# A change to a kernel

A Trainium2 kernel in Tile. Each change is traced through the code before it is run; then its result is given, and at the end why.

## The inputs

From the reference program:

~~~python
D_MODEL = 1024
BATCH = 1
SEQ = 256
DEPTH = 2
HEAD_DIM = 64
ATT_HEADS = D_MODEL // HEAD_DIM
ATT_WIDTH = ATT_HEADS * HEAD_DIM
ROT_DIM = HEAD_DIM // 4
ROPE_THETA = 500000.0
DILATED_PATTERNS = ((128, 1), (512, 4), (2048, 16))
MAX_REACH = 2048
Q_BLOCK = 128
SSM_WIDTH = D_MODEL // 2
SSM_GROUP = 16
SSM_GROUPS = SSM_WIDTH // SSM_GROUP
SSM_STATE = 64
POOL_WIDTH = 2 * D_MODEL
POOL_WINDOWS = (2, 4, 8, 16)
POOL_GROUP = POOL_WIDTH // len(POOL_WINDOWS)
EVEN_IN = 4 * ATT_WIDTH + 2 * SSM_WIDTH
EVEN_OUT = ATT_WIDTH + SSM_WIDTH
ODD_IN = 2 * POOL_WIDTH
N_EVEN = (DEPTH + 1) // 2
N_ODD = DEPTH // 2
RMS_EPS = 1e-6
RET_HEAD_DIM = 128
RET_WIDTH = D_MODEL // 2
RET_HEADS = RET_WIDTH // RET_HEAD_DIM
HGRN_HEAD_DIM = 128
HGRN_WIDTH = D_MODEL - RET_WIDTH
HGRN_HEADS = HGRN_WIDTH // HGRN_HEAD_DIM
MIX_WIDTH = RET_WIDTH + HGRN_WIDTH
IN_WIDTHS = [RET_WIDTH] * 4 + [HGRN_WIDTH] * 5
IN_COLS = sum(IN_WIDTHS)
RET_CHUNK = 128
HGRN_CHUNK = 64
ROPE_BASE = 10000.0
def setup_inputs(seed=0):
    out = dict(first_inputs(seed))
    for name, value in second_inputs(seed + 1).items():
        if name != "x":
            out[name + "_2"] = value
    return out
def setup_inputs(seed=0):
    import zlib
    import numpy as np
    out = dict(_drawn_inputs(seed))
    spreads = {}
    factors = {'ssm_a_re': 8.0,
     'ssm_glu_b': 5.917,
     'norm1_g_2': 2.822,
     'ret_norm_g_2': 6.363,
     'hgrn_norm_g_2': 6.573,
     'lower_bounds_2': 8.0,
     'norm2_g_2': 4.292,
     'final_norm_g_2': 2.832}
    for name, (base, spread) in spreads.items():
        noise = np.random.default_rng([zlib.crc32(name.encode()), seed]).standard_normal(out[name].shape)
        drawn = base * np.exp(spread * noise) if base else spread * noise
        out[name] = __import__('jax').numpy.asarray(drawn.astype(out[name].dtype))
    for name, factor in factors.items():
        out[name] = (out[name] * factor).astype(out[name].dtype)
    return out
~~~

## The kernel

This version passes the check below. Parts that the changes do not touch are left out, as marked.

~~~python
import math
from contextlib import ExitStack
import numpy as np
import concourse.bass as bass
import concourse.tile as tile
from concourse import mybir
from concourse._compat import with_exitstack
F32 = mybir.dt.float32
F32R = mybir.dt.float32r
BF16 = mybir.dt.bfloat16
I32 = mybir.dt.int32
U8 = mybir.dt.uint8
AF = mybir.ActivationFunctionType
OP = mybir.AluOpType
MAGIC = 12582912.0
EPS = 1e-6
D = 1024
T = 256
LEVELS = (1, 2, 4, 8, 16, 32, 64)
class Space:
    def __init__(self, *sizes):
        self.sizes = sizes
        self.log = []
        self.plan = None
        self.hook = None
        self.at = 0
    def event(self, *e):
        self.log.append(e)
    def take(self, n, region):
        k = self.at
        self.at += 1
        self.event("take", k, n, region)
        return k, (self.plan[0][k] if self.plan else 0)
    def give(self, k):
        self.event("give", k)
        if self.hook:
            self.hook()
    def place(self, order=(), size_of=None):
# ... lines 39 to 56 left out
        for r, size in enumerate(self.sizes):
            live, boxes = [], [(-1, -1, 0, 0)] + (gaps if r else [])
            for k, (t, n, reg) in take.items():
                if reg != r:
                    continue
                live = [x for x in live if x[2] > t]
                at = 0
                for a, b, _ in sorted(live):
                    if a - at >= n:
                        break
                    at = max(at, b)
                assert at + n <= size, ("no space", r, at + n)
                live.append((at, at + n, end.get(k, last)))
                addr[k] = at
                boxes.append((t, end.get(k, last), at, at + n))
            B.append(np.array(boxes, dtype=np.int64))
        waddr, when = {}, {}
        nxt = 0
        def room(r, n, t, d, grid):
            size = self.sizes[r]
            busy = sorted((x[2], x[3]) for x in B[r][(B[r][:, 0] < d) & (B[r][:, 1] > t)])
            spots = [size - n] + [a - n for a, _ in reversed(busy)]
            if grid:
                spots = list(range(size - n, -1, -BLOCK)) + (spots if grid == 1 else [])
            for a in spots:
                if 0 <= a <= size - n and not any(x < a + n and a < y for x, y in busy):
                    return a
            return None
        for t in range(last):
            while nxt < len(order):
                w = order[nxt]
                n, d = size_of(w), done[w]
                for r in range(len(self.sizes)):
                    spot = room(r, n, t, d, GRID.get(w[0], 0))
                    if spot is not None:
                        break
                else:
                    assert used[w] > t, ("weight does not fit", w)
                    break
                waddr[w] = (r, spot)
                when.setdefault(t, []).append(w)
                B[r] = np.vstack([B[r], [[t, d, spot, spot + n]]])
                nxt += 1
        return addr, waddr, when
class Buf:
    def __init__(self, space, region, ap, shape, dt):
        self.space, self.base = space, ap
        self.n = int(np.prod(shape))
        self.k, self.a = space.take(self.n, region)
        self.set(shape, dt)
    def set(self, shape, dt):
        self.ap = view(self.base[:, self.a:self.a + self.n], shape, dt)
    def __getitem__(self, k):
        return self.ap[k]
    def free(self):
        self.space.give(self.k)
def view(ap, shape, dt):
    if dt is not F32 and dt is not F32R:
        ap = ap.bitcast(dt)
    if len(shape) > 1:
        names = "abcdefg"[:len(shape)]
        ap = ap.rearrange("p (%s) -> p %s" % (" ".join(names), " ".join(names)),
                          **{k: s for k, s in zip(names[1:], shape[1:])})
    return ap
TUNE = dict(ssm=0.8, h0=0.55, h1=1.0, pr=0, pl=0, hg=2.0, rs=0.3, ro=1.0, pre=3)
KM = 2
BLOCK = 2048
GRID = dict(w_gate_2=2, w_up_2=2, w_down_2=2, w_out_2=2, even_w_in=1, even_w_out=1, odd_w_in=1, odd_w_out=1, w_in_2=1)
SLAB = 32 * 1024
RSLAB = 14 * 1024 + 512
@with_exitstack
def tile_net(ctx, tc, A, out, phases, space, rspace):
    nc = tc.nc
    const = ctx.enter_context(tc.tile_pool(name="const", bufs=1))
    rpool = ctx.enter_context(tc.tile_pool(name="rpool", bufs=1))
    small = ctx.enter_context(tc.tile_pool(name="small", bufs=4))
    psum = ctx.enter_context(tc.tile_pool(name="psum", bufs=4, space=bass.MemoryType.PSUM))
    slab = const.tile([128, SLAB], F32, name="slab")
    second = [None, 0]
    ring = []
    def second_is(dt):
        if dt is F32R and second[1] is not dt:
            second[:] = [rpool.tile([128, RSLAB], F32R, tag="second", name="rslab"), dt]
            ring[:] = [[Buf(rspace, 0, second[0], [512], F32R) for _ in range(4)] for _ in range(2)]
        elif dt is F32:
            for b in sum(ring, []):
                b.free()
            second[:] = [rpool.tile([128, RSLAB], F32, tag="second", name="mslab"), dt]
            space.event("open")
            pump()
    def act(shape, dt=F32):
        if dt is F32R:
            return Buf(rspace, 0, second[0], shape, dt)
        if second[1] is F32:
            return Buf(space, 1, second[0], shape, dt)
        return Buf(space, 0, slab, shape, dt)
    def mm():
        return psum.tile([128, 512], F32, tag="mm", name="mm", bufs=4)
    def ax():
        return psum.tile([128, 512], F32, tag="ax", name="ax", bufs=4)
    held = []
    def work(shape, dt=F32):
        b = act(shape, dt)
        held.append(b)
        return b.ap
    W = {}
    def w_src(item):
        name, idx, lay, r0, r1, c0, c1 = item
        a = A[name]
        if lay == "pack":
            return a
        for k in idx:
            a = a[k]
        if lay == "pk":
            return a.rearrange("(p k) f -> p k f", p=128)[:, r0:r1, c0:c1]
        if lay == "kp":
            return a.rearrange("(k p) f -> p k f", p=128)[:, r0:r1, c0:c1]
        return a.rearrange("g (k p) f -> p g k f", p=128)[:, r0:r1]
    def pump():
        if space.plan is None:
            return
        _, waddr, when = space.plan
        for t in sorted(when):
            if t >= len(space.log):
                break
            for item in when.pop(t):
                src = w_src(item)
                shape = list(src.shape[1:])
                n = int(np.prod(shape))
                r, a = waddr[item]
                W[item] = view((second[0] if r else slab)[:, a:a + n], shape, F32)
                nc.sync.dma_start(W[item], src)
    space.hook = pump
    def weight(item):
        space.event("use", item)
        if space.plan is None:
            src = w_src(item)
            shape = list(src.shape[1:])
            return view(slab[:, 0:int(np.prod(shape))], shape, F32)
        pump()
        return W[item]
    def done(item):
        space.event("done", item)
        pump()
    def pack(name, w=None):
        w = weight(pack_item(name)) if w is None else w
        r, at = {}, 0
        for nm, shape in PACKS[name][0]:
            n = int(np.prod(shape))
            r[nm] = view(w[:, at:at + n], list(shape), F32)
            at += n
        return r
    bg = []
    def strand(g, rate):
        bg.append([g, rate, 0.0])
    def tick():
        for b in list(bg):
            b[2] += b[1]
            while b[2] >= 1.0:
                b[2] -= 1.0
                try:
                    next(b[0])
                except StopIteration:
                    bg.remove(b)
                    break
    def drain(*gs):
        while bg:
            tick()
        for g in gs:
            for _ in g:
                pass
    cnt = [0]
    pre = []
    def presplit(ph):
        if ph not in phases:
            return
        item = FIRST[ph]
        w = weight(halves(item)[0])
        for j in range(TUNE["pre"]):
            pre.append(split_(w[:, j, :]))
    def split(w):
        if pre:
            return pre.pop(0)
        if TUNE["pr"]:
            with tc.high_priority(TUNE["pr"]):
                return split_(w)
        return split_(w)
    def split_(w):
        n = w.shape[-1]
        hi, lo = (r[cnt[0] % 4].ap for r in ring)
        nc.scalar.activation(hi, w, AF.Copy)
        cnt[0] += 1
        e = nc.gpsimd if TUNE["pl"] and cnt[0] % TUNE["pl"] == 0 else nc.vector
        e.tensor_tensor(lo, w, hi, op=OP.subtract)
        return hi, lo
    def proj_tok(w, ks, xs, ps, first, last):
        for j, k in enumerate(ks):
            hi, lo = split(w[:, j, :])
            for i in range(2):
                s = slice(i * 128, i * 128 + 128)
                st, sp = first and j == 0, last and j == len(ks) - 1
                nc.tensor.matmul(ps[i], lhsT=xs[0][:, k, s], rhs=hi, start=st, stop=False)
                nc.tensor.matmul(ps[i], lhsT=xs[1][:, k, s], rhs=hi, start=False, stop=False)
                nc.tensor.matmul(ps[i], lhsT=xs[0][:, k, s], rhs=lo, start=False, stop=sp)
            tick()
    def proj_T(w, ks, xs, ps, first=True, last=True):
        for j, k in enumerate(ks):
            hi, lo = split(w[:, j, :])
            for c in range(4):
                o = ps[c // 2].rearrange("p (a t) -> p a t", a=2)[:, c % 2, :]
                s = slice(c * 128, c * 128 + 128)
                st = first and j == 0 and c % 2 == 0
                sp = last and j == len(ks) - 1
                nc.tensor.matmul(o, lhsT=hi[:, s], rhs=xs[0][:, k, :], start=st, stop=False, skip_group_check=True)
                nc.tensor.matmul(o, lhsT=hi[:, s], rhs=xs[1][:, k, :], start=False, stop=False, skip_group_check=True)
                nc.tensor.matmul(o, lhsT=lo[:, s], rhs=xs[0][:, k, :], start=False, stop=sp, skip_group_check=True)
            tick()
    def halves(item):
        name, idx, lay, r0, r1, c0, c1 = item
        m = (r0 + r1) // 2
        return [(name, idx, lay, r0, m, c0, c1), (name, idx, lay, m, r1, c0, c1)]
    def dense_tok(item, xs):
        ps = [mm(), mm()]
        for n, h in enumerate(halves(item)):
            proj_tok(weight(h), range(h[3], h[4]), xs, ps, n == 0, n == 1)
            done(h)
        return ps
    def dense_T(item, xs, ps):
        for n, h in enumerate(halves(item)):
            proj_T(weight(h), range(h[3], h[4]), xs, ps, n == 0, n == 1)
            done(h)
        return ps
    def dense_rows(item, xs, k0, ps, first, last):
        two = halves(item)
        w = [weight(h) for h in two]
        def part(n, j, hf):
            proj_tok(w[n][:, j:j + 1, hf * 512:hf * 512 + 512], [k0 + 2 * n + j], xs, [ps[0][hf], ps[1][hf]],
                     first and n == 0 and j == 0, last and n == 1 and j == 1)
        if last:
            for m in range(8):
                part(m // 2 % 2, m % 2, m // 4)
            for h in two:
                done(h)
        else:
            for m in range(8):
                part(m // 4, m // 2 % 2, m % 2)
                if m % 4 == 3:
                    done(two[m // 4])
    def sink(n):
        return small.tile([128, n], BF16, tag="sink", name="sink", bufs=1)
    def rstd_from(ss, n, width):
        v = small.tile([128, n], F32, tag=f"rv{n}", name="rv")
        nc.vector.tensor_scalar(v, ss, 1.0 / width, EPS, op0=OP.mult, op1=OP.add)
        r = small.tile([128, n], F32, tag=f"rr{n}", name="rr")
        nc.gpsimd.tensor_tensor(r, v, mhalf[:, 0:1].to_broadcast([128, n]), op=OP.pow)
        return r
    stats = []
    def rstd_of(ss):
        v = small.tile([128, 2], F32, tag="rv2", name="rv")
        nc.vector.scalar_tensor_tensor(v, ss[:, 0:2], EPS, ss[:, 2:4], op0=OP.add, op1=OP.add)
        r = small.tile([128, 2], F32, tag="rr2", name="rr")
        nc.gpsimd.tensor_tensor(r, v, mhalf[:, 0:1].to_broadcast([128, 2]), op=OP.pow)
        return r
    def square(acc, d, dve=False):
        if dve:
            nc.vector.scalar_tensor_tensor(sink(512), d, 1.0 / D, d, op0=OP.mult, op1=OP.mult, accum_out=acc)
        else:
            nc.scalar.activation(sink(512), d, AF.Square, scale=1.0 / 32, accum_out=acc)
    def x_piece(i, h, dve=False):
        if not stats:
            stats.append(small.tile([128, 4], F32, tag="xss", name="xss"))
        square(stats[0][:, 2 * h + i:2 * h + i + 1], xr[:, i, 512 * h:512 * h + 512], dve)
    def x_stats():
        if not stats:
            for h in range(2):
                for i in range(2):
                    x_piece(i, h, i == 1)
        return rstd_of(stats.pop())
    def x_add(i, h, y):
        s = slice(512 * h, 512 * h + 512)
        nc.vector.tensor_tensor(xr[:, i, s], xr[:, i, s], y, op=OP.add)
        x_piece(i, h)
    def diag(r):
        dg = [small.tile([128, 128], F32, tag="diag", name="diag", bufs=2) for _ in range(2)]
        for i in range(2):
            nc.vector.tensor_scalar(dg[i], ident, r[:, i:i + 1], None, op0=OP.mult)
        return dg
    def turned(gain, dg):
        hi = act([8, 256], F32R)
        lo = act([8, 256], F32R)
        for g in range(4):
            p = ax().rearrange("p (a t) -> p a t", a=2)
            for a in range(2):
                k = 2 * g + a
                for i in range(2):
                    nc.tensor.matmul(p[:, a, i * 128:i * 128 + 128], lhsT=xr[:, i, 128 * k:128 * k + 128], rhs=dg[i],
                                     start=True, stop=True, skip_group_check=True)
            for a in range(2):
                k = 2 * g + a
                nc.scalar.activation(hi[:, k, :], p[:, a, :], AF.Copy, scale=gain[:, k:k + 1])
                nc.vector.scalar_tensor_tensor(lo[:, k, :], p[:, a, :], gain[:, k:k + 1], hi[:, k, :],
                                               op0=OP.mult, op1=OP.subtract)
        return hi, lo
    def norm_T(gain):
        return turned(gain, diag(x_stats()))
    def raw_T(gain):
        xs = turned(gain, (ident, ident))
        return xs, x_stats()
    def silu2(outp, ps, shape):
        b = act([512])
        t = b.ap
        tv = t if len(shape) == 1 else t.rearrange("p (a b) -> p a b", a=shape[0])
        nc.scalar.activation(tv, ps, AF.Tanh, scale=0.5)
        nc.vector.scalar_tensor_tensor(outp, tv, 1.0, ps, op0=OP.add, op1=OP.mult)
        b.free()
    def post_add(ps, row):
        ss = small.tile([128, 4], F32, tag="yss", name="yss")
        t = work([4, 512])
        for h in range(2):
            for i in range(2):
# ... lines 377 to 381 left out
        for h in range(2):
            for i in range(2):
                s = slice(512 * h, 512 * h + 512)
                nc.vector.scalar_tensor_tensor(xr[:, i, s], t[:, 2 * h + i], r[:, i:i + 1], xr[:, i, s],
                                               op0=OP.mult, op1=OP.add)
                x_piece(i, h)
    xr = const.tile([128, 2, D], F32, name="xr")
    nc.sync.dma_start(xr, A["x"][0].rearrange("(i p) d -> p i d", p=128))
    ident = const.tile([128, 128], F32, name="ident")
    nc.gpsimd.dma_start(ident, A["ident"])
    gtile = const.tile([128, PACKS["pG"][1]], F32, name="gtile")
    gains = pack("pG", gtile)
    ones = const.tile([128, 128], F32, name="ones")
    nc.gpsimd.memset(ones, 1.0)
    mhalf = const.tile([128, 1], F32, name="mhalf")
    nc.vector.memset(mhalf, -0.5)
    def phase_A():
        V, G, S = nc.vector, nc.gpsimd, nc.scalar
# ... lines 400 to 405 left out
        def s16():
            return work([16])
        def vexp(x):
            y, n, r, u, o = s16(), s16(), s16(), s16(), s16()
# ... lines 410 to 424 left out
        V.tensor_tensor(th, aim, dt, op=OP.mult)
        V.tensor_scalar(n, th, 1.0 / (2 * math.pi), MAGIC, op0=OP.mult, op1=OP.add)
        V.tensor_scalar(n, n, MAGIC, None, op0=OP.subtract)
# ... lines 428 to 433 left out
        phi, ph, pl = s16(), s16(), s16()
# ... lines 435 to 437 left out
        V.tensor_scalar(ph, phi, big, big, op0=OP.add, op1=OP.subtract)
        V.tensor_tensor(pl, phi, ph, op=OP.subtract)
        V.tensor_tensor(t0, are, dt, op=OP.mult)
        rho = vexp(t0)
        def sincos(so, co, f, tmp):
            S.activation(so, f, AF.Sin, scale=6.2831845)
            S.activation(tmp, f, AF.Abs)
            S.activation(co, tmp, AF.Sin, scale=-6.2831845, bias=hpi[:, 0:1])
        hpi = work([1])
        V.memset(hpi, math.pi / 2)
        def chunk(col):
            return ("even_w_in", (0,), "kp", 0, 8, col, col + 512)
# ... lines 450 to 456 left out
            def table1(ct):
                f0, f1 = act([4, 256]), act([4, 256])
                for jj in range(4):
                    S.activation(f0[:, jj], trow, AF.Copy, scale=ph[:, 4 * ct + jj:4 * ct + jj + 1])
                V.tensor_scalar(f1.ap, f0.ap, MAGIC, MAGIC, op0=OP.add, op1=OP.subtract)
                f0v, f1v = (x.ap.rearrange("p a t -> p (a t)") for x in (f0, f1))
                G.tensor_tensor(f0v, f0v, f1v, op=OP.subtract)
                G.tensor_tensor(f1.ap, trow[:, None, :].to_broadcast([128, 4, 256]),
                                pl[:, 4 * ct:4 * ct + 4, None].to_broadcast([128, 4, 256]), op=OP.mult)
                G.tensor_tensor(f0v, f0v, f1v, op=OP.add)
                tab[ct] = (f0, f1)
            def table2(ct):
                f0, f1 = tab[ct]
                f0v, f1v = (x.ap.rearrange("p a t -> p (a t)") for x in (f0, f1))
                V.tensor_scalar(f1.ap, f0.ap, MAGIC, MAGIC, op0=OP.add, op1=OP.subtract)
                G.tensor_tensor(f0v, f0v, f1v, op=OP.subtract)
            def table3(ct):
                f0, f1 = tab[ct]
                sn, cs = act([4, 256]), act([4, 256])
                sincos(sn.ap, cs.ap, f0.ap, f1.ap)
                f0.free()
                f1.free()
                bp = act([2, 4, 128])
                for m, b in enumerate((b_re, b_im)):
                    G.tensor_tensor(bp[:, m].rearrange("p j (h n) -> p (j h) n", h=2),
                                    b[:, ct, :][:, None, :].to_broadcast([128, 8, 64]),
                                    bmask[:, :, None].to_broadcast([128, 8, 64]), op=OP.mult)
                tab[ct] = (sn, cs, bp)
            def rot(ct, jj):
                sn, cs, _ = tab[ct]
                return (x[:, jj][:, None, :].to_broadcast([128, 2, 256]) for x in (cs, sn))
            def enter(ct, jj):
                pb = ax().rearrange("p (a t) -> p a t", a=2)
                for m in range(2):
                    nc.tensor.matmul(pb[:, m, :], lhsT=tab[ct][2][:, m, jj], rhs=uT[:, ct, :], start=True, stop=True,
                                     skip_group_check=True)
                cb, sb = rot(ct, jj)
                ra, rb = act([2, 256]), act([2, 256])
                V.tensor_tensor(ra.ap, pb, cb, op=OP.mult)
                V.tensor_tensor(rb.ap, pb, sb, op=OP.mult)
                G.tensor_tensor(ra[:, 0], ra[:, 0], rb[:, 1], op=OP.add)
                G.tensor_tensor(ra[:, 1], ra[:, 1], rb[:, 0], op=OP.subtract)
                pend[ct, jj] = (ra, rb)
# ... lines 500 to 619 left out
        def qk_chunk(c, isq, dst):
            col = (0 if isq else 1024) + 512 * c
            ps = dense_tok(chunk(col), xs)
            for i in range(2):
# ... lines 624 to 629 left out
                t = [small.tile([128, 8, 8], F32, tag=f"rp{m}", name=f"rp{m}", bufs=2) for m in range(4)]
# ... lines 631 to 641 left out
        def v_chunk(c, dst):
            col = 2048 + 512 * c
            ps = dense_tok(chunk(col), xs)
            for i in range(2):
                S.activation(dst[:, i], ps[i], AF.Copy, scale=0.5)
        def gT_chunk(col, dst):
            ps = dense_T(chunk(col), xs, [mm(), mm()])
            for a in range(2):
                silu2(dst[:, 2 * a:2 * a + 2, :], ps[a].rearrange("p (a t) -> p a t", a=2), [2])
        def heads(qT, kT, vt, sgT, mo):
            nb = k2["nbias"]
            sc, tr = {}, {}
            def scores(ct, hh):
# ... lines 655 to 657 left out
                st = small.tile([128, 6], F32, tag="hst", name="hst")
# ... lines 659 to 674 left out
            def turn(ct, hh):
                pt = ax()
                s = sc.pop((ct, hh))
                for m in range(3):
                    nc.tensor.transpose(pt[:, 128 * m:128 * m + 128], s[:, 128 * m:128 * m + 128], ident)
                s.free()
                s = act([384])
                S.activation(s.ap, pt[:, 0:384], AF.Copy)
                tr[ct, hh] = s
# ... lines 684 to 712 left out
        def group(c, rest):
            qT, kT = act([4, 256]), act([4, 256])
            qk_chunk(c, True, qT)
            qk_chunk(c, False, kT)
            vt = act([2, 512])
            v_chunk(c, vt)
            sgT = act([4, 256])
            gT_chunk(3072 + 512 * c, sgT)
            mo = (act([4, 256], F32R), act([4, 256], F32R))
            return heads(qT, kT, vt, sgT, mo), mo
# ... lines 723 to 745 left out
    def phase_B():
        V = nc.vector
# ... lines 748 to 753 left out
        def axs():
            return [ax(), ax()]
# ... lines 756 to 774 left out
        def out_mm(g, z):
            item = ("odd_w_out", (0,), "kp", 4 * g, 4 * g + 4, 0, 1024)
            dense_rows(item, z, 0, yp, g == 0, g == 3)
            z[0].free()
            z[1].free()
# ... lines 780 to 822 left out
    def phase_C(L):
        V, G = nc.vector, nc.gpsimd
# ... lines 825 to 829 left out
        rh = small.tile([128, 2], F32, tag="rh", name="rh")
        V.tensor_scalar(rh, rx, 0.5, None, op0=OP.mult)
        rhv = small.tile([128, 2], F32, tag="rhv", name="rhv")
# ... lines 833 to 846 left out
        def chunk(n):
            return ("w_in_2", (L,), "kp", 0, 8, 512 * n, 512 * n + 512)
        def tok(n):
            return dense_tok(chunk(n), xs)
        lfh, lfl, kTT = [], [], []
        for d, n in enumerate((5, 6)):
# ... lines 853 to 856 left out
            for i in range(2):
                nc.scalar.activation(kk[:, i], ps[i], AF.Tanh, scale=rh[:, i:i + 1])
                if L == 0:
                    nc.scalar.activation(e[:, i], ps[i], AF.Abs, scale=rx[:, i:i + 1])
                    V.tensor_scalar(z[:, i], ps[i], rx[:, i:i + 1], 0.0, op0=OP.mult, op1=OP.min)
                else:
                    V.tensor_scalar(e[:, i], ps[i], rx[:, i:i + 1], -44.0, op0=OP.mult, op1=OP.max)
            nc.scalar.activation(e.ap, e.ap, AF.Exp, scale=-1.0)
# ... lines 865 to 868 left out
            V.tensor_tensor(z.ap, z.ap, e.ap, op=OP.subtract)
            nc.scalar.activation(lh.ap, z.ap, AF.Copy)
            V.tensor_tensor(ll.ap, z.ap, lh.ap, op=OP.subtract)
            V.tensor_scalar(kk.ap, kk.ap, -0.5, 0.5, op0=OP.mult, op1=OP.add)
            if L:
                V.tensor_tensor(kk.ap, kk.ap, lb[:, None, :].to_broadcast([128, 2, 512]), op=OP.mult)
            for i in range(2):
                p = ax().rearrange("p (c t) -> p c t", c=4)
                for m in range(4):
                    nc.tensor.transpose(p[:, m, :], kk[:, i, m * 128:m * 128 + 128], ident)
                nc.scalar.activation(kt[:, :, i * 128:i * 128 + 128], p, AF.Copy)
            z.free()
            kk.free()
# ... lines 882 to 888 left out
        qTT = act([4, 256])
        ps = dense_T(chunk(4), xs, [mm(), mm()])
        pr = ax()
        dg = diag(rx)
        for i in range(2):
            nc.tensor.matmul(pr[:, 128 * i:128 * i + 128], lhsT=ones, rhs=dg[i], start=True, stop=True,
                             skip_group_check=True)
        rrow = act([256])
        nc.scalar.activation(rrow.ap, pr[:, 0:256], AF.Copy)
        for a in range(2):
            q = act([2, 256])
# ... lines 900 to 909 left out
        PT = [act([4, 256]) for _ in range(2)]
# ... lines 911 to 914 left out
        def hgrn():
            for i in range(2):
                zs = []
                for hp in range(2):
                    E = []
                    for m in range(4):
                        e = act([2, 512])
                        for hh in range(2):
                            h = 2 * hp + hh
                            lh, ll = (lfh[0], lfl[0]) if m < 2 else (lfh[1], lfl[1])
                            p = ax()
                            s = slice(h * 128, h * 128 + 128)
                            nc.tensor.matmul(p, lhsT=lh[:, i, s], rhs=mf[:, m, 64 * i:64 * i + 512], start=True, stop=False)
                            nc.tensor.matmul(p, lhsT=ll[:, i, s], rhs=mf[:, m, 64 * i:64 * i + 512], start=False, stop=True)
# ... lines 929 to 931 left out
                    zk, zq = act([2, 7, 128]), act([2, 7, 128])
                    hs = slice(2 * hp, 2 * hp + 2)
                    ts = slice(i * 128, i * 128 + 128)
                    for m, (src, dst, half) in enumerate(((kTT[0], zk, 0), (qTT, zq, 1), (kTT[1], zk, 1), (qTT, zq, 0))):
                        for l, B in enumerate(LEVELS):
# ... lines 937 to 940 left out
                        yield
                    zf, zb = (zk128, zq128) if i == 0 else (zq128, zk128)
                    sf, sb = (kTT[0], qTT) if i == 0 else (qTT, kTT[1])
                    for m in range(2):
                        tq = slice(i * 128 + 64 * m, i * 128 + 64 * m + 64)
                        G.tensor_tensor(zf[:, hs, tq], E[m][:, :, 448 * i:448 * i + 64], sf[:, hs, tq], op=OP.mult)
                        G.tensor_tensor(zb[:, hs, tq], E[2 + m][:, :, 448 * i:448 * i + 64], sb[:, hs, tq], op=OP.mult)
# ... lines 948 to 954 left out
                    for hh in range(2):
                        nc.tensor.matmul(p[:, 128 * hh:128 * hh + 128], lhsT=kd[:, hh], rhs=qTT[:, 2 * hp + hh, ts],
                                         start=True, stop=True, skip_group_check=True)
                    dst = PT[i][:, hs, ts]
                    nc.scalar.activation(dst, p[:, 0:256].rearrange("p (h t) -> p h t", h=2), AF.Copy)
                    kd.free()
                    for l in range(7):
                        p = ax()
                        for hh in range(2):
                            nc.tensor.matmul(p[:, 128 * hh:128 * hh + 128], lhsT=zk[:, hh, l], rhs=zq[:, hh, l],
                                             start=True, stop=True, skip_group_check=True)
                        V.copy_predicated(dst, mk.bitcast(I32)[:, l, :][:, None, :].to_broadcast([128, 2, 128]),
                                          p[:, 0:256].rearrange("p (h t) -> p h t", h=2))
# ... lines 968 to 974 left out
            for j in range(2):
                p = ax()
                for h in range(4):
                    o = 1 - j
                    nc.tensor.matmul(p[:, 128 * h:128 * h + 128], lhsT=zk128[:, h, j * 128:j * 128 + 128],
                                     rhs=zq128[:, h, o * 128:o * 128 + 128], start=True, stop=True,
                                     skip_group_check=True)
                nc.scalar.activation(PT[j][:, :, o * 128:o * 128 + 128], p.rearrange("p (h t) -> p h t", h=4), AF.Copy)
            yield
        def hgrn_out():
            for i in range(2):
                p = ax()
                for h in range(4):
                    s = slice(h * 128, h * 128 + 128)
                    for j in range(2):
                        nc.tensor.matmul(p[:, s], lhsT=PT[j][:, h, i * 128:i * 128 + 128], rhs=hv[:, j, s],
                                         start=(j == 0), stop=(j == 1), skip_group_check=True)
                ss = small.tile([128, 1], F32, tag="hss", name="hss")
                nc.scalar.activation(sink(512), p, AF.Square, accum_out=ss)
# ... lines 994 to 1000 left out
        def to_mix(a, i, c0, g):
# ... lines 1002 to 1004 left out
            p = ax().rearrange("p (c t) -> p c t", c=4)
            ts = slice(i * 128, i * 128 + 128)
            for m in range(4):
                nc.tensor.transpose(p[:, m, :], a[:, m * 128:m * 128 + 128], ident)
            b = act([4, 128])
            V.scalar_tensor_tensor(b.ap, p, 0.5, g[:, :, None].to_broadcast([128, 4, 128]), op0=OP.mult, op1=OP.mult)
            nc.scalar.activation(mxh[:, c0:c0 + 4, ts], b.ap, AF.Copy)
            V.tensor_tensor(mxl[:, c0:c0 + 4, ts], b.ap, mxh[:, c0:c0 + 4, ts], op=OP.subtract)
            b.free()
        def silu_tok(n, dst):
            ps = tok(n)
            for i in range(2):
                t = act([512])
                nc.scalar.activation(t.ap, ps[i], AF.Tanh, scale=rh[:, i:i + 1])
                V.scalar_tensor_tensor(dst[:, i], t.ap, 1.0, ps[i], op0=OP.add, op1=OP.mult)
                t.free()
        strand(hgrn(), TUNE["hg"])
        pvs = tok(7)
        for i in range(2):
            nc.scalar.activation(hv[:, i], pvs[i], AF.Copy, scale=rhv[:, i:i + 1])
        def rope(n):
            ps = tok(n)
            xT = act([4, 256])
            for i in range(2):
                a, b = act([512]), act([512])
                t, t2 = act([4, 64]), act([4, 64])
                nc.scalar.activation(a.ap, ps[i], AF.Copy, scale=rx[:, i:i + 1])
                av = a.ap.rearrange("p (h c d) -> p h c d", c=2, d=64)
                bv = b.ap.rearrange("p (h c d) -> p h c d", c=2, d=64)
# ... lines 1034 to 1042 left out
                for m in range(4):
                    nc.tensor.transpose(p[:, m, :], b[:, m * 128:m * 128 + 128], ident)
                nc.scalar.activation(xT[:, :, i * 128:i * 128 + 128], p, AF.Copy)
                for x in (t, t2, a, b):
                    x.free()
# ... lines 1048 to 1052 left out
        RP = []
        dec = pack(f"pD{L}")["decay"]
        def ret_scores():
            RP.extend(act([4, 256]) for _ in range(2))
            for h in range(4):
                p = ax().rearrange("p (j t) -> p j t", j=2)
                for j in range(2):
                    nc.tensor.matmul(p[:, j, :], lhsT=rT[1][:, h, j * 128:j * 128 + 128], rhs=rT[0][:, h, :],
                                     start=True, stop=True, skip_group_check=True)
                for j in range(2):
                    V.tensor_tensor(RP[j][:, h, :], p[:, j, :], dec[:, h, j, :], op=OP.mult)
# ... lines 1064 to 1067 left out
        def ret_out():
            for i in range(2):
                p = ax()
                for h in range(4):
                    s = slice(h * 128, h * 128 + 128)
                    for j in range(2):
                        nc.tensor.matmul(p[:, s], lhsT=RP[j][:, h, i * 128:i * 128 + 128], rhs=rv[:, j, s],
                                         start=(j == 0), stop=(j == 1), skip_group_check=True)
                ss = small.tile([128, 4], F32, tag="ss4", name="ss4")
                a = act([4, 128])
# ... lines 1078 to 1094 left out
        for i in range(2):
            nc.scalar.activation(rv[:, i], ps[i], AF.Copy, scale=rx[:, i:i + 1])
        strand(ret_out(), TUNE["ro"])
        silu_tok(8, sgh)
        xs[0].free()
        xs[1].free()
        drain(hgrn_out())
        for b in PT + RP + [hv, zk128, zq128, sgh, sgr, rv]:
            b.free()
        pump()
        ps = [[mm(), mm()], [mm(), mm()]]
        for k in range(2):
            item = ("w_out_2", (L,), "kp", 4 * k, 4 * k + 4, 0, 1024)
            dense_rows(item, mix, 4 * k, ps, k == 0, k == 1)
        mix[0].free()
        mix[1].free()
        for h in range(2):
            for i in range(2):
                x_add(i, h, ps[i][h])
    def phase_M(L):
        V, G = nc.vector, nc.gpsimd
        second_is(F32)
        gain, wr = gains[f"norm2_g{L}"], gains[f"w_router{L}"]
        i32, tri = gains["iota32"], gains["tri"]
        V.tensor_tensor(wr, wr, gains[f"norm2_r{L}"][:, :, None].to_broadcast([128, 8, 32]), op=OP.mult)
        xT = act([8, 256])
        pl = ax()
        def logits(k):
            c = slice(32 * (k % 4), 32 * (k % 4) + 32)
            nc.tensor.matmul(pl[c, 0:256], lhsT=wr[:, k, :], rhs=xT[:, k, :], start=(k < 4), stop=(k > 3),
                             skip_group_check=True)
        for g in range(4):
            p = mm().rearrange("p (a t) -> p a t", a=2)
            for a in range(2):
                for i in range(2):
                    k = 2 * g + a
                    nc.tensor.transpose(p[:, a, i * 128:i * 128 + 128], xr[:, i, 128 * k:128 * k + 128], ident)
            if g < 3:
                nc.scalar.activation(xT[:, 2 * g:2 * g + 2, :], p, AF.Copy)
            else:
                V.tensor_copy(xT[:, 2 * g:2 * g + 2, :], p)
            if g == 2:
                for k in range(4):
                    logits(k)
        for k in range(4, 8):
            logits(k)
        r = x_stats()
        xT.free()
        lg = work([256])
        V.tensor_copy(lg, pl[:, 0:256])
        pt = ax()
        for i in range(2):
            nc.tensor.matmul(pt[:, 16 * i:16 * i + 16], lhsT=lg[:, 128 * i:128 * i + 128], rhs=gains["join"],
                             start=True, stop=True, skip_group_check=True)
        ptv = pt[:, 0:32].rearrange("p (i e) -> p i e", i=2)
        mx = small.tile([128, 2], F32, tag="mx", name="mx")
        V.tensor_reduce(mx, ptv, axis=mybir.AxisListType.X, op=OP.max)
        V.scalar_tensor_tensor(mx, mx, -1.0, r, op0=OP.mult, op1=OP.mult)
        af = small.tile([128, 2, 16], F32, tag="af", name="af", bufs=1)
        sm = small.tile([128, 2], F32, tag="sm", name="sm")
        for i in range(2):
            nc.scalar.activation(af[:, i], ptv[:, i], AF.Exp, scale=r[:, i:i + 1], bias=mx[:, i:i + 1],
                                 accum_out=sm[:, i:i + 1])
        V.reciprocal(sm, sm)
        V.tensor_tensor(af, af, sm[:, :, None].to_broadcast([128, 2, 16]), op=OP.mult)
        pa = ax()
        for i in range(2):
            nc.tensor.transpose(pa[0:16, 128 * i:128 * i + 128], af[:, i], ident)
        at = work([256])[0:16]
        V.tensor_copy(at, pa[0:16, 0:256])
        wk = work([256])[0:16]
        src = at
        for k in range(4):
            m8 = small.tile([16, 8], F32, tag="m8", name="m8")
            V.max(out=m8, in_=src)
            V.match_replace(out=wk, in_to_replace=m8, in_values=src, imm_value=-1.0)
            src = wk
        pp = ax()
        for i in range(2):
            nc.tensor.transpose(pp[:, 16 * i:16 * i + 16], wk[:, 128 * i:128 * i + 128], ident[0:16, 0:16])
        sel = small.tile([128, 2, 16], F32, tag="sel", name="sel", bufs=1)
        V.tensor_scalar(sel, pp[:, 0:32].rearrange("p (i e) -> p i e", i=2), 0.0, None, op0=OP.is_lt)
        pc = ax()
        nc.tensor.matmul(pc[:, 0:32], lhsT=tri, rhs=sel.rearrange("p i e -> p (i e)"), start=True, stop=False,
                         skip_group_check=True)
        nc.tensor.matmul(pc[:, 16:32], lhsT=ones, rhs=sel[:, 0], start=False, stop=True, skip_group_check=True)
        pos = small.tile([128, 2, 16], F32, tag="pos", name="pos", bufs=1)
        V.tensor_tensor(pos, pc[:, 0:32].rearrange("p (i e) -> p i e", i=2), sel, op=OP.mult)
        xe = act([8, 512])
        def gather(gr, e0, e1, ks):
            n, m = 32 * (e1 - e0), len(ks)
            p = ax()
            for j, k in enumerate(ks):
                for i in range(2):
                    nc.tensor.matmul(p[:, n * j:n * j + n], lhsT=xr[:, i, k::8], rhs=gr[:, i, :],
                                     start=(i == 0), stop=(i == 1), skip_group_check=True)
            d = xe[:, ks[0]:ks[0] + m, 32 * e0:32 * e1]
            if m == 1 and ks[0] % 2:
                nc.scalar.activation(d[:, 0], p[:, 0:n], AF.Copy, scale=gain[:, ks[0]:ks[0] + 1])
            else:
                V.tensor_tensor(d, p[:, 0:n * m].rearrange("p (k c) -> p k c", k=m),
                                gain[:, ks[0]:ks[0] + m, None].to_broadcast([128, m, n]), op=OP.mult)
        g0 = act([2, 4, 32])
        V.tensor_tensor(g0.ap, pos[:, :, 0:4, None].to_broadcast([128, 2, 4, 32]),
                        i32[:, None, None, :].to_broadcast([128, 2, 4, 32]), op=OP.is_equal)
        V.tensor_tensor(g0.ap, g0.ap, r[:, :, None, None].to_broadcast([128, 2, 4, 32]), op=OP.mult)
        g0v = g0.ap.rearrange("p i e c -> p i (e c)")
        gather(g0v, 0, 4, range(0, 2))
        gather(g0v, 0, 4, range(2, 4))
        ohs = act([2, 16, 32])
        gr = act([2, 16, 32])
        af5 = small.tile([128, 2, 16], F32, tag="af5", name="af5", bufs=1)
        V.tensor_scalar(af5, af, 0.5, None, op0=OP.mult)
        for i in range(2):
            V.tensor_tensor(ohs[:, i], pos[:, i, :, None].to_broadcast([128, 16, 32]),
                            i32[:, None, :].to_broadcast([128, 16, 32]), op=OP.is_equal)
            G.tensor_tensor(gr[:, i], ohs[:, i], r[:, i:i + 1, None].to_broadcast([128, 16, 32]), op=OP.mult)
            G.tensor_tensor(ohs[:, i], ohs[:, i], af5[:, i, :, None].to_broadcast([128, 16, 32]), op=OP.mult)
        grv = gr.ap.rearrange("p i e c -> p i (e c)")
        yb = act([1024])
        G.memset(yb.ap, 0.0)
        y = None
        for e in range(16):
            es = slice(32 * e, 32 * e + 32)
            pgu = []
            for nm in ("w_gate_2", "w_up_2"):
                p = ax()
                for k0 in range(0, 8, KM):
                    if e == 0 and nm == "w_gate_2" and k0 < 4:
                        gather(g0v, 0, 4, range(k0 + 4, k0 + 6))
                    item = (nm, (L, e), "pk", k0, k0 + KM, 0, 1024)
                    w = weight(item)
                    for k in range(KM):
                        for c in range(4):
                            kk = k0 + k
                            nc.tensor.matmul(p[32 * c:32 * c + 32, 0:256], lhsT=xe[:, kk, es],
                                             rhs=w[:, k, 256 * c:256 * c + 256], start=(kk == 0), stop=(kk == 7),
                                             skip_group_check=True)
                    done(item)
                pgu.append(p)
            if e == 0:
                g0.free()
            if e == 2:
                for k in range(8):
                    gather(grv[:, :, 128:512], 4, 16, [k])
                gr.free()
            t, h = act([256]), act([256])
            nc.scalar.activation(t.ap, pgu[0][:, 0:256], AF.Tanh, scale=0.5)
            V.scalar_tensor_tensor(t.ap, t.ap, 1.0, pgu[0][:, 0:256], op0=OP.add, op1=OP.mult)
            V.tensor_tensor(h.ap, t.ap, pgu[1][:, 0:256], op=OP.mult)
            p = ax()
            for a in range(2):
                nc.tensor.transpose(p[:, 128 * a:128 * a + 128], h[:, 128 * a:128 * a + 128], ident)
            hT = act([2, 128])
            V.tensor_copy(hT.ap, p[:, 0:256].rearrange("p (a t) -> p a t", a=2))
            t.free()
            h.free()
            p = ax()
            for k0 in range(0, 8, KM):
                item = ("w_down_2", (L, e), "kp", k0, k0 + KM, 0, 1024)
                w = weight(item)
                for k in range(KM):
                    kf = k0 + k
                    cc, a = kf // 2, kf % 2
                    for c in range(4):
                        nc.tensor.matmul(p[32 * c:32 * c + 32, 0:256], lhsT=hT[:, a, 32 * cc:32 * cc + 32],
                                         rhs=w[:, k, 256 * c:256 * c + 256], start=(kf == 0), stop=(kf == 7),
                                         skip_group_check=True)
                done(item)
            hT.free()
            b = yb
            for c in range(4):
                q = slice(32 * c, 32 * c + 32)
                if c % 2:
                    nc.scalar.activation(b[q, 256 * c:256 * c + 256], p[q, 0:256], AF.Copy)
                else:
                    V.tensor_copy(b[q, 256 * c:256 * c + 256], p[q, 0:256])
            p = ax()
            for i in range(2):
                for c in range(4):
                    nc.tensor.matmul(p[32 * c:32 * c + 32, 128 * i:128 * i + 128], lhsT=ohs[:, i, e, :], rhs=ident,
                                     start=True, stop=True, skip_group_check=True)
            sT = act([256])
            nc.scalar.activation(sT.ap, p[:, 0:256], AF.Copy)
            if y is None:
                y = [[mm(), mm()], [mm(), mm()]]
            for i in range(2):
                for hf in range(2):
                    nc.tensor.matmul(y[i][hf], lhsT=sT[:, 128 * i:128 * i + 128], rhs=b[:, 512 * hf:512 * hf + 512],
                                     start=(e == 0), stop=(e == 15))
            sT.free()
        for hf in range(2):
            for i in range(2):
                x_add(i, hf, y[i][hf])
        for b in [yb, xe, ohs] + held:
            b.free()
        held[:] = []
        space.event("close")
    for ph in phases:
        pump()
        if ph == ("B" if "B" in phases else phases[0]):
            nc.scalar.dma_start(gtile, A["pG"])
        for b in held:
            b.free()
        held[:] = []
        if ph[0] in "ABC":
            second_is(F32R)
        if ph == "A":
            phase_A()
        elif ph == "B":
            phase_B()
        elif ph[0] == "C":
            phase_C(int(ph[1]))
        elif ph[0] == "M":
            phase_M(int(ph[1]))
        elif ph == "F":
            frow = pack("pF")["final_norm_g"]
            r = x_stats()
            for i in range(2):
                nc.vector.scalar_tensor_tensor(xr[:, i], xr[:, i], r[:, i:i + 1], frow, op0=OP.mult, op1=OP.mult)
                nc.sync.dma_start(out[0, i * 128:i * 128 + 128, :], xr[:, i])
            done(pack_item("pF"))
    if phases[-1] != "F":
        nc.sync.dma_start(out[0].rearrange("(i p) d -> p i d", p=128), xr)
def pack_item(name):
    return (name, (), "pack", 0, 0, 0, 0)
def _packs():
    p = {}
    p["pA"] = [("pre_norm0", (8,)), ("ssm_a_re", (16,)), ("ssm_a_im", (16,)), ("ssm_log_dt", (16,)), ("trow", (256,)),
               ("ssm_b_re", (4, 64)), ("ssm_b_im", (4, 64)), ("ssm_c_re", (16, 16)), ("ssm_c_im", (16, 16)),
               ("bmask", (8,)), ("ssm_d", (4,)), ("ssm_glu_b", (4,)), ("ropc", (2, 8)), ("rops", (2, 8))]
    p["pA2"] = [("nbias", (384,)), ("post_norm0", (1024,))]
    p["pB"] = [("pre_norm1", (8,)), ("pool_scale", (16,)), ("icnt", (4, 16)), ("post_norm1", (1024,))]
    for L in range(2):
        p[f"pE{L}"] = [("hmat", (4, 576))] + ([("lower0", (512,)), ("lower1", (512,))] if L else [])
        p[f"pH{L}"] = [("hmask", (7, 128))]
        p[f"pR{L}"] = [("rotc", (2, 64)), ("rots", (2, 64))]
        p[f"pD{L}"] = [("decay", (4, 2, 256))]
    p["pG"] = [("iota32", (32,)), ("tri", (128,)), ("join", (16,))]
    for L in range(2):
        p["pG"] += [(f"norm1_g{L}", (8,)), (f"ret_norm_g{L}", (4,)), (f"hgrn_norm_g{L}", (4,)),
                    (f"norm2_g{L}", (8,)), (f"norm2_r{L}", (8,)), (f"w_router{L}", (8, 32))]
    p["pF"] = [("final_norm_g", (1024,))]
    return {k: (v, sum(int(np.prod(s)) for _, s in v)) for k, v in p.items()}
PACKS = _packs()
# ... lines 1340 to 1370 left out
def _split_items(p):
    for ph in "ABC":
        for k in [k for k in p if k[0] == ph]:
            r = []
            for w in p[k]:
                name, idx, lay, r0, r1, c0, c1 = w
                if lay in ("pk", "kp") and name != "ssm_glu_w":
                    m = (r0 + r1) // 2
                    r += [(name, idx, lay, r0, m, c0, c1), (name, idx, lay, m, r1, c0, c1)]
                else:
                    r.append(w)
            p[k] = r
    return p
PLAN = _split_items(_plan())
FIRST = {"B": ("odd_w_in", (0,), "kp", 0, 8, 0, 512)}
FIRST.update({f"C{L}": ("w_in_2", (L,), "kp", 0, 8, 2560, 3072) for L in range(2)})
PHASES = ("A", "B", "C0", "M0", "C1", "M1", "F")
def w_floats(item):
    name, idx, lay, r0, r1, c0, c1 = item
    if lay == "pack":
        return PACKS[name][1]
    return (r1 - r0) * (2048 if lay == "g" else c1 - c0)
def build(nc, aps, out, phases):
    import concourse.bacc as bacc
    space = Space(SLAB, RSLAB)
    nc0 = bacc.Bacc("TRN2", target_bir_lowering=False, num_devices=1)
    aps0 = {k: nc0.dram_tensor(a.tensor.name, a.shape, F32, kind="ExternalInput").ap() for k, a in aps.items()}
    out0 = nc0.dram_tensor("out0", out.shape, F32, kind="ExternalOutput").ap()
    tc0 = tile.TileContext(nc0)
    tc0.__enter__()
    rspace = Space(RSLAB)
    tile_net(tc0, aps0, out0, phases, space, rspace)
    order = [w for ph in phases for w in PLAN[ph]]
    real, rreal = Space(SLAB, RSLAB), Space(RSLAB)
    real.plan = space.place(order, w_floats)
    rreal.plan = rspace.place()
    with tile.TileContext(nc) as tc:
        tile_net(tc, aps, out, phases, real, rreal)
def _constants():
# ... lines 1410 to 1418 left out
    def tiles(a):
        return np.ascontiguousarray(a.reshape(2, 128, -1).transpose(1, 0, 2))
# ... lines 1421 to 1441 left out
    for l, B in enumerate(LEVELS):
# ... lines 1443 to 1445 left out
        mid2 = (second // B) * B
        cs = slice(64 * l + 64, 64 * l + 128)
        hm[0, :, cs] = (r > first[None]) & (r < mid1[None])
        hm[1, :, cs] = (r >= mid2[None]) & (r <= second[None])
        hm[2, :, cs] = (r >= mid2[None]) & (r < second[None])
        hm[3, :, cs] = (r >= first[None]) & (r < mid1[None])
        same = (s[:, None] // (2 * B)) == (s[None, :] // (2 * B))
# ... lines 1453 to 1462 left out
def joined(a, name):
    return np.concatenate([a[k].reshape(128, -1) for k, _ in PACKS[name][0]], axis=1)
def _layout(inputs):
    a = {k: np.ascontiguousarray(v) for k, v in inputs.items()}
    def states(v):
        return np.ascontiguousarray(v[0].reshape(16, 2, 64).transpose(1, 2, 0).reshape(128, 16))
# ... lines 1469 to 1475 left out
    def every(v):
        return np.broadcast_to(v.reshape(1, -1), (128, v.size))
# ... lines 1478 to 1501 left out
def kernel(**inputs):
# ... lines 1503 to 1507 left out
    for name, a in arrays.items():
        feed[f"in_{name}_dram"] = a
        aps[name] = nc.dram_tensor(f"in_{name}_dram", a.shape, mybir.dt.from_np(a.dtype), kind="ExternalInput").ap()
    out = nc.dram_tensor("out_0_dram", (1, T, D), F32, kind="ExternalOutput").ap()
# ... lines 1512 to 1515 left out
~~~

## The check

Each version is built for the chip and then run in the instruction-level simulator with its race detector on. The run must end, and the outputs must be finite and agree with the reference within bounds. A version can fail by a data race, a semaphore race, a deadlock, NaN or inf, wrong values, a read of memory that it has not written, or a refusal by the build. The simulator fills memory that was never written with NaN and refuses most reads of bytes that still belong to an earlier tile. Tile gives a tile its slot at its first write; tiles of one tag take their slots in the order in which the code first writes them, while other ready work may be reordered; a deadlock over slots is found when the kernel is built. The race detector takes semaphore waits and drains, with what follows from them, as order. Queue order serves between TensorE's matmuls and transposes, except in the row-tile case below; on another engine it does not order a compute instruction's write after an earlier compute instruction's read, whatever the distance. It also counts as data races, when nothing orders them, two engines on one PSUM bank and 32-partition quadrant, reads included; two matmuls from different row tiles of one tiling mode into one bank and quadrant; and two Pool instructions in which different Q7 cores both read or both write the same 16 partitions, the cores being counted from each operand's start partition. A wait on an engine's compute instruction covers its earlier compute instructions. Most reads of SBUF or PSUM bytes last written under another tensor's name are refused, padding included.

## Change 1, to the kernel above

~~~diff
--- before.py
+++ after.py
@@ -123,7 +123,7 @@
 BLOCK = 2048
 GRID = dict(w_gate_2=2, w_up_2=2, w_down_2=2, w_out_2=2, even_w_in=1, even_w_out=1, odd_w_in=1, odd_w_out=1, w_in_2=1)
 SLAB = 32 * 1024
-RSLAB = 14 * 1024 + 512
+RSLAB = 15 * 1024 + 256
 @with_exitstack
 def tile_net(ctx, tc, A, out, phases, space, rspace):
     nc = tc.nc
@@ -1140,12 +1140,13 @@
             logits(k)
         r = x_stats()
         xT.free()
-        lg = work([256])
-        V.tensor_copy(lg, pl[:, 0:256])
+        lg = act([256])
+        V.tensor_copy(lg.ap, pl[:, 0:256])
         pt = ax()
         for i in range(2):
             nc.tensor.matmul(pt[:, 16 * i:16 * i + 16], lhsT=lg[:, 128 * i:128 * i + 128], rhs=gains["join"],
                              start=True, stop=True, skip_group_check=True)
+        lg.free()
         ptv = pt[:, 0:32].rearrange("p (i e) -> p i e", i=2)
         mx = small.tile([128, 2], F32, tag="mx", name="mx")
         V.tensor_reduce(mx, ptv, axis=mybir.AxisListType.X, op=OP.max)
@@ -1160,9 +1161,9 @@
         pa = ax()
         for i in range(2):
             nc.tensor.transpose(pa[0:16, 128 * i:128 * i + 128], af[:, i], ident)
-        at = work([256])[0:16]
+        bufs = [act([256]) for _ in range(2)]
+        at, wk = (b[0:16] for b in bufs)
         V.tensor_copy(at, pa[0:16, 0:256])
-        wk = work([256])[0:16]
         src = at
         for k in range(4):
             m8 = small.tile([16, 8], F32, tag="m8", name="m8")
@@ -1172,6 +1173,8 @@
         pp = ax()
         for i in range(2):
             nc.tensor.transpose(pp[:, 16 * i:16 * i + 16], wk[:, 128 * i:128 * i + 128], ident[0:16, 0:16])
+        for b in bufs:
+            b.free()
         sel = small.tile([128, 2, 16], F32, tag="sel", name="sel", bufs=1)
         V.tensor_scalar(sel, pp[:, 0:32].rearrange("p (i e) -> p i e", i=2), 0.0, None, op0=OP.is_lt)
         pc = ax()
@@ -1211,8 +1214,6 @@
             G.tensor_tensor(gr[:, i], ohs[:, i], r[:, i:i + 1, None].to_broadcast([128, 16, 32]), op=OP.mult)
             G.tensor_tensor(ohs[:, i], ohs[:, i], af5[:, i, :, None].to_broadcast([128, 16, 32]), op=OP.mult)
         grv = gr.ap.rearrange("p i e c -> p i (e c)")
-        yb = act([1024])
-        G.memset(yb.ap, 0.0)
         y = None
         for e in range(16):
             es = slice(32 * e, 32 * e + 32)
@@ -1262,13 +1263,8 @@
                                          skip_group_check=True)
                 done(item)
             hT.free()
-            b = yb
-            for c in range(4):
-                q = slice(32 * c, 32 * c + 32)
-                if c % 2:
-                    nc.scalar.activation(b[q, 256 * c:256 * c + 256], p[q, 0:256], AF.Copy)
-                else:
-                    V.tensor_copy(b[q, 256 * c:256 * c + 256], p[q, 0:256])
+            yv = act([256])
+            V.tensor_copy(yv.ap, p[:, 0:256])
             p = ax()
             for i in range(2):
                 for c in range(4):
@@ -1278,17 +1274,20 @@
             nc.scalar.activation(sT.ap, p[:, 0:256], AF.Copy)
             if y is None:
                 y = [[mm(), mm()], [mm(), mm()]]
-            for i in range(2):
-                for hf in range(2):
-                    nc.tensor.matmul(y[i][hf], lhsT=sT[:, 128 * i:128 * i + 128], rhs=b[:, 512 * hf:512 * hf + 512],
-                                     start=(e == 0), stop=(e == 15))
+            for hf in range(2):
+                for i in range(2):
+                    for a in range(2):
+                        q = slice(64 * hf + 32 * a, 64 * hf + 32 * a + 32)
+                        nc.tensor.matmul(y[i][hf][:, 256 * a:256 * a + 256], lhsT=sT[q, 128 * i:128 * i + 128],
+                                         rhs=yv[q, :], start=(e == 0 and a == 0), stop=(e == 15),
+                                         skip_group_check=True)
+            yv.free()
             sT.free()
         for hf in range(2):
             for i in range(2):
                 x_add(i, hf, y[i][hf])
-        for b in [yb, xe, ohs] + held:
+        for b in [xe, ohs]:
             b.free()
-        held[:] = []
         space.event("close")
     for ph in phases:
         pump()
~~~

### Trace

1. The diff, hunk by hunk.
- `RSLAB` grows from 14848 to 15616 floats; it sizes the tiles of tag "second" and region 1 of `Space`.
- `lg` moves from `work` to `act` and is freed after the "join" matmuls.
- `at` and `wk` come from `bufs`, freed after the `pp` transposes.
- `yb` and its `G.memset` are removed.
- Four quadrant copies into `yb` become one `V.tensor_copy(yv.ap, p[:, 0:256])`.
- The scatter into `y[i][hf]` becomes eight matmuls per expert with K = 32, operands at partitions `q`, output columns `256 * a`, `start=(e == 0 and a == 0)`.
- The closing frees drop `yb` and `held`; `held[:] = []` goes.

2. Does SBUF still hold everything? Per partition:
- `slab` is 32768 × 4 = 131072 bytes.
- "second" was 59392 bytes and is now 15616 × 4 = 62464, 3072 more.
- `xr` is 8192 bytes; `ident` and `ones` are 512 each; `mhalf` is 4.
- `gtile` is (176 + 2 × 288) × 4 = 752 × 4 = 3008 bytes.
- The sum is 205764 bytes.

The `small` pool adds `sink` 1024, `diag` 2 × 512 = 1024, four `rp` tags 4 × 2 × 256 = 2048, and `af`, `af5`, `sel`, `pos` 4 × 128 = 512. The printed small tags at four slots (xss, yss, rv2, rr2, hst, rh, rhv, hss, ss4, mx, sm, m8, further rv/rr widths) are about 16 × 4 × 32 = 2048 if each slot takes 32 bytes. That brings the total to about 212420.

The Trainium skill, page "SBUF — State Buffer", gives about 208 KiB usable, so a few hundred bytes remain. Other `small` tags may stand in the left-out lines of `heads`, `ret_out` and `phase_B`, so the total cannot be closed. The printed lines fit, narrowly.

3. Early frees of `lg` and `bufs`. In phase M `second[1] is F32`, so `act` gives views of the single tile "mslab". `free()` only logs "give" for the planner.
- `lg` is written on 128 partitions by `V.tensor_copy(lg.ap, pl[:, 0:256])`, read by two matmuls, then freed.
- `at` is written by `V.tensor_copy(at, pa[0:16, 0:256])` before `V.max` reads it.
- `wk` is written by `match_replace` at k = 0 and last read by the `pp` transposes, before the free.

A later owner of those bytes, `xe` or a weight from `nc.sync.dma_start(W[item], src)`, is traced after the last reader and lies in the same tile, so Tile's write-after-read tracking orders it. Part of `place` is left out. No printed line reads the three buffers after their frees.

4. `held`. No `work(` call remains in `phase_M`; `x_add`, `x_stats` and `gather` make none. The phase loop empties `held` before each phase, so it is empty at "close" and the dropped lines free nothing.

5. Removed `yb`. The memset supplied zeros off the block diagonal and a Pool-to-TensorE wait; the new matmuls read no such zeros. The down projection writes `p[32 * c:32 * c + 32, 0:256]` for c = 0..3, so all 128 partitions × 256 columns hold data. The single VectorE copy reads one PSUM input and writes the whole of `yv` before any matmul reads it. It waits on the last down matmul, and ScalarE no longer touches that bank. Its VectorE neighbours, the `hT` copy and the next expert's `scalar_tensor_tensor`, use other buffers; reuse of freed bytes is tracked as in step 3.

6. The mathematics of the new scatter. Quadrant c of `yv` holds the 32 slots × features 256c..256c+255. `sT` holds the same slot × token matrix in each quadrant, since `lhsT=ohs[:, i, e, :]` does not depend on c.

| hf | a | q | quadrant | output | features |
|---|---|---|---|---|---|
| 0 | 0 | 0:32 | 0 | `y[i][0][:, 0:256]` | 0..255 |
| 0 | 1 | 32:64 | 1 | `y[i][0][:, 256:512]` | 256..511 |
| 1 | 0 | 64:96 | 2 | `y[i][1][:, 0:256]` | 512..767 |
| 1 | 1 | 96:128 | 3 | `y[i][1][:, 256:512]` | 768..1023 |

`x_add(i, hf, y[i][hf])` adds to columns 512·hf onward, which agrees. Both operands start at the same partition, one of 0/32/64/96, and the output [128, 256] fp32 lies within one bank, so the operands are legal.

7. Accumulation flags. Each `y[i][hf]` is one [128, 512] fp32 bank.
- At e = 0, a = 0 the start clears the written-bits of the bank on all four quadrants and writes columns 0:256.
- At e = 0, a = 1 there is no start, the bits of 256:512 are clear, and the matmul overwrites.
- At e = 1, e = 8 and e = 15 both halves have their bits set and accumulate.

The Trainium skill, page "PSUM — Partial Sum Buffer", names this idiom as working when the columns are disjoint. Executed in order, the sums are right. The four `mm` slots hold `y`, and everything else in the loop uses `ax`, so no slot cycle arises.

8. Do two row tiles meet in one bank? Take e = 0, hf = 0, i = 0.
- The a = 0 matmul has `lhsT=sT[0:32, 0:128]`, row tile 0, and writes `y[0][0][:, 0:256]` on partitions 0..127.
- The next instruction, a = 1, has `lhsT=sT[32:64, 0:128]`, row tile 32, in the same 32-row tiling mode, and writes `y[0][0][:, 256:512]`. That is the same bank and the same four quadrants.

What orders them? Both are TensorE instructions. The data waits of the second are on `sT` (ScalarE) and `yv` (VectorE), the same writers the first waits on, and neither writer follows the first matmul. The columns are disjoint, so no data dependency joins the pair. Tile gives two TensorE instructions queue order only, and no drain or manual edge is printed between them. The check excludes queue order across row tiles.

The same PSUM page warns that different row tiles cannot access one bank at the same time, that software must synchronise them, and that such writes into one bank and quadrant raise the collision error. The old code used K = 128 with no row tiling. The `logits`, gate, up and down matmuls separate their outputs by quadrant.

The pair recurs at i = 1, at hf = 1 with row tiles 64 and 96, and in every expert through e = 15. Reordering does not help, because a = 0 and a = 1 always share a bank within one expert with no wait on TensorE between them. This is an unordered bank conflict.

9. Weighing. Values, flags and buffer lifetimes close. A build refusal for space would come earliest, but the printed bytes fit and only unseen tags could tip the sum, so it stays a possibility. The conflict of step 8 follows from printed lines on every schedule and is first met in phase M0 at e = 0, hf = 0, i = 0, between a = 0 and a = 1. The version is expected to build and then fail with a data race on the PSUM bank of `y[0][0]`.

Verdict before the run: it fails with a data race (chance of passing: 7 in 100).

### Result

The version failed with a data race.

~~~text
PsumBankConflict: PSUM bank conflict (core 0): PE WRITE(mm_5549) and the earlier PE WRITE(mm_5549) both use PSUM bank 6, partitions 0-31, and nothing orders them: the earlier instruction is PE instruction #3200 and engine PE is only synchronized with PE instructions through #3196. PSUM collision: two Tensor Engine matmuls from different row tiles (stationary operands at SBUF partitions 0 and 32, tiling mode 32x128) write the same PSUM bank quadrant (partitions 0-127 and 0-127) without ordering. The PE array runs different row tiles of one tiling mode concurrently; on trn2 this is NRT error 1004 (PSUM_COLLISION) at 4 or more fp32 columns per matmul and silently wrong sums at 1-2 columns.
Prior Instruction I-5553 :  PE Matmult wait:S[Activation_49]>=613 out=[dt.float32@mm_5549_set:[[512, 128], [1, 256]]] in=[dt.float32@mslab_5304_set+4096:[[15616, 32], [1, 256]], dt.float32@mslab_5304_set+6400:[[15616, 32], [1, 128]]] start_tensor_calc=True stop_tensor_calc=False tile_size=(32, 128) tile_position=(0, 0) 
Current Instruction I-5554 :  PE Matmult out=[dt.float32@mm_5549_set+256:[[512, 128], [1, 256]]] in=[dt.float32@mslab_5304_set+503808:[[15616, 32], [1, 256]], dt.float32@mslab_5304_set+506112:[[15616, 32], [1, 128]]] start_tensor_calc=False stop_tensor_calc=False tile_size=(32, 128) tile_position=(32, 0) 
~~~

## Trying a fix

Step 8 found it: I-5553 and I-5554 are the a = 0 and a = 1 matmuls, at row tiles 0 and 32, both on mm_5549, which is `y[0][0]`. Giving each quadrant of `yv` its own bank, split by i, removes every such pair.

~~~diff
--- before.py
+++ after.py
@@ -1274,17 +1274,19 @@
             nc.scalar.activation(sT.ap, p[:, 0:256], AF.Copy)
             if y is None:
-                y = [[mm(), mm()], [mm(), mm()]]
-            for hf in range(2):
+                y = [mm() for _ in range(4)]
+            for c in range(4):
+                q = slice(32 * c, 32 * c + 32)
                 for i in range(2):
-                    for a in range(2):
-                        q = slice(64 * hf + 32 * a, 64 * hf + 32 * a + 32)
-                        nc.tensor.matmul(y[i][hf][:, 256 * a:256 * a + 256], lhsT=sT[q, 128 * i:128 * i + 128],
-                                         rhs=yv[q, :], start=(e == 0 and a == 0), stop=(e == 15),
-                                         skip_group_check=True)
+                    nc.tensor.matmul(y[c][:, 256 * i:256 * i + 256], lhsT=sT[q, 128 * i:128 * i + 128],
+                                     rhs=yv[q, :], start=(e == 0 and i == 0), stop=(e == 15),
+                                     skip_group_check=True)
             yv.free()
             sT.free()
         for hf in range(2):
             for i in range(2):
-                x_add(i, hf, y[i][hf])
+                for a in range(2):
+                    s = slice(512 * hf + 256 * a, 512 * hf + 256 * a + 256)
+                    V.tensor_tensor(xr[:, i, s], xr[:, i, s], y[2 * hf + a][:, 256 * i:256 * i + 256], op=OP.add)
+                x_piece(i, hf)
         for b in [xe, ohs]:
             b.free()
~~~

Each `y[c]` is written by row tile 32c alone, so queue order serves inside it. Two token halves of 256 columns fill one bank, and four `mm` slots suffice as before. The start at e = 0, i = 0 clears the bank; i = 1 overwrites. Each 512-column addition becomes two, before `x_piece`. SBUF is unchanged. The remaining risk is a fault later in the experts or in M1 that the early stop hid, which seems small. Chance of passing: 90 in 100.

The patched version passed the check.

The run confirms the whole kernel with one row tile per `y[c]` bank; the patched version was not run on a chip. It cures the fault: the two row tiles no longer share a bank, and no wait was added. The K = 32 scatter and the removal of `yb` stay. It gives up the calls to `x_add` in phase M, with eight additions of 256 columns in place of four of 512. No hunk was tested alone.

## Why change 1 failed

Different row tiles of one tiling mode may not write one PSUM bank and quadrant without synchronisation, even at disjoint columns. The rule is in the message and in the Trainium skill, "PSUM — Partial Sum Buffer". Before the change, each scatter matmul spanned K = 128, so no two row tiles existed and queue order served.

A chip would be harmed: that page reports error 1004 from 4 fp32 columns per matmul, and these write 256 (not run on a chip).

The trace in hindsight. Step 8 decided it. One sentence of step 3 is false: `free()` does not only log "give", since `give` also calls `self.hook()`, which is `pump` and may issue weight DMAs at that point. The conclusion of that step stands, because each free follows the last reader; it rested partly on the left-out `place`. The sums of step 2 recount to 205764 and 212420 bytes; its 2048 for small tags was an estimate, and left-out lines could hold more tags. The result settles that doubt, since the version was built and ran as far as the scatter. The message confirms e = 0 and hf = 0 of step 9; phase M0 and i = 0 are likely but not named. The flags of step 7 were not run to the end in the failing version; the patched version ran a different layout, with the start at i = 0, to the end. The quadrants and features of step 6 are kept there, and its values passed.

To carry over. When a change replaces a K = 128 matmul by matmuls on partition slices of the operands, list for each PSUM bank the start partitions of the `lhsT` operands that write it. Two different starts in one tiling mode into one bank and quadrant need separate PSUM tiles, a wait or an explicit drain; disjoint columns do not separate them.
